# A change to a kernel

A Trainium2 kernel in Tile for eight cores. Each change is traced through the code before it is run; then its result is given, and at the end why.

## The inputs

From the reference program:

~~~python
D_MODEL = 1024
BATCH = 1
SEQ = 4096
DEPTH = 1
N_META = 16
LRU_WIDTH = 1024
LRU_HEADS = 8
LRU_BLOCK = LRU_WIDTH // LRU_HEADS
CONV_WIDTH = 4
LRU_C = 8.0
RET_HEADS = 8
RET_QK_DIM = 64
RET_V_DIM = 128
RET_QK_WIDTH = RET_HEADS * RET_QK_DIM
RET_WIDTH = RET_HEADS * RET_V_DIM
CHUNK = 128
ROPE_BASE = 10000.0
MIX_WIDTH = LRU_WIDTH + RET_WIDTH
SPLIT_SIZES = (LRU_WIDTH, LRU_WIDTH, RET_QK_WIDTH, RET_QK_WIDTH, RET_WIDTH, RET_WIDTH)
IN_WIDTH = sum(SPLIT_SIZES)
EPS = 1e-6
kernel_name = 'hymba_style_rglru_retention_hybrid'
_first_inputs = setup_float32
_narrow_inputs = setup_float32
~~~

The reference program's inputs, by name, type and shape, before any split over the cores:

~~~text
x: bfloat16 [1, 4096, 1024]
meta_tokens: bfloat16 [16, 1024]
norm_gain: bfloat16 [1, 1024]
w_in: bfloat16 [1, 1024, 5120]
conv_w: bfloat16 [1, 4, 1024]
conv_b: bfloat16 [1, 1024]
w_rg: bfloat16 [1, 8, 128, 128]
b_rg: bfloat16 [1, 1024]
w_ig: bfloat16 [1, 8, 128, 128]
b_ig: bfloat16 [1, 1024]
lru_lambda: bfloat16 [1, 1024]
ret_norm_gain: bfloat16 [1, 1024]
w_out: bfloat16 [1, 2048, 1024]
final_norm_gain: bfloat16 [1024]
~~~

## The kernel

This version passes the check below. Parts that the changes do not touch are left out, as marked.

~~~python
import numpy as np
import ml_dtypes
import concourse.bass as bass
import concourse.tile as tile
from concourse import mybir
from concourse.kernels.custom_comms.operand import get_peer_info
from concourse.libnrt import PhysicalAddress, logical_to_physical_core_id
F32 = mybir.dt.float32
BF = mybir.dt.bfloat16
ACT = mybir.ActivationFunctionType
ALU = mybir.AluOpType
GROUPS = [list(range(8))]
NT = 528
PRE = 16
EPS = 1e-6
SET_EXP = "exp_and_others"
SET_LN = "natural_log_exp_and_others"
SET_SQRT = "sqrt_and_others"
SET_SILU = "silu_and_others"
C_LX, C_LG, C_Q, C_K, C_V, C_RG = 0, 1024, 2048, 2560, 3072, 4096
def input_shard_spec():
    return {}
def _tables():
# ... lines 24 to 69 left out
    return cb, cs, cf, wd.astype(ml_dtypes.bfloat16)
def _peer0(arm):
    base = arm.logical - arm.logical % 8
    return PhysicalAddress.from_phys(
        logical_to_physical_core_id(base, arm.node_id_4), node_id=arm.node_id_4
    )
def kernel(tc: tile.TileContext, ins: dict, outs: list) -> None:
    nc = tc.nc
    PE, DVE, SC, PL, SP = nc.tensor, nc.vector, nc.scalar, nc.gpsimd, nc.sync
# ... lines 79 to 86 left out
    with ExitStack() as es:
# ... lines 88 to 90 left out
        drp = es.enter_context(tc.tile_pool(name="drp", bufs=1, space=bass.MemoryType.DRAM))
# ... lines 92 to 95 left out
        pid = SP.partition_id()
        cb = cst.tile([128, 4096], BF, name="cb")
        ident = cst.tile([128, 128], BF, name="ident")
        maskb = cb[:].rearrange("p (n j a c) -> p n a j c", n=4, j=4, a=2)
        cs = cst.tile([128, 2, NT], BF, name="cs")
        cf = cst.tile([128, 251], F32, name="cf")
# ... lines 102 to 108 left out
        xs = big.tile([128, 4, 1024], BF, name="xs")
        fg = cst.tile([128, 1024], BF, name="fg")
        wd = big.tile([128, 28, 128], BF, name="wd")
        with tc.sbuf_pool(name="st", bufs=1) as st:
            warm = st.tile([128, 512], BF, name="warm")
            DVE.memset(warm[:], 0.0)
            wps = psB.tile([128, 512], F32, name="wps", tag="B")
            for n in range(13):
                PE.matmul(wps[:], warm[:, 0:128], warm[:], start=True, stop=True)
            vrowN = st.tile([8, 128], BF, name="vrowN")
            vrowA = cst.tile([72, 128], BF, name="vrowA")
            xp = st.tile([128, 128], BF, name="xp")
            mt = st.tile([128, 128], BF, name="mt")
            def vload(eng, dst, nm):
                eng.dma_start(out=dst, in_=ins[nm][0, :].rearrange("(t c) -> t c", c=128))
            def load_x(eng, reg, c):
                eng.dma_start(out=xs[:, c, :], in_=x[0, bass.ds(reg * 512 + c * 128, 128), :])
# ... lines 126 to 140 left out
            for n, nm in ((0, "conv_b"), (3, "lru_lambda"), (1, "b_rg"), (2, "b_ig"), (4, "ret_norm_gain")):
                vload(PL, vrowA[32 + n * 8 : 40 + n * 8, :], nm)
            def put_w(t, col, parts=1):
                n = 512 // parts
                for b in range(parts):
                    SP.dma_start(
                        out=t[:, :, b * n : (b + 1) * n],
                        in_=w_in[0, :, col + b * n : col + (b + 1) * n].rearrange("(k p) c -> p k c", p=128),
                    )
            def load_w(col, name, parts=1, hold=False):
                t = wp.tile([128, 8, 512], BF, name=name, tag="w")
                if not hold:
                    put_w(t, col, parts)
                return t
            w_lx = [load_w(C_LX, "wlx0", 2)]
            w_k = load_w(C_K, "wk")
            wg = big.tile([128, 2, 8, 128], BF, name="wg")
# ... lines 158 to 171 left out
            for e in range(2):
                for hf in range(2):
                    t = wp.tile([128, 8, 512], BF, name=f"wo{e}{hf}", tag="w")
# ... lines 175 to 181 left out
            vec = cst.tile([128, 10, 8], F32, name="vec")
            cw = [vec[:, n, :] for n in range(4)]
            convb, lam, rgain, gain = vec[:, 4, :], vec[:, 7, :], vec[:, 8, :], vec[:, 9, :]
            hb = cst.tile([128, 2, 8], F32, name="hb")
            uT = big.tile([128, 8, NT], BF, name="uT")
            xpre = st.tile([128, 128], BF, name="xpre")
            ss = st.tile([128, 5], F32, name="ss")
            rs = st.tile([128, 5], F32, name="rs")
            def sumsq(c, eng):
                src, w = (xs[:, c], 1024) if c < 4 else (xpre[:], 128)
                junk = st.tile([128, 1024], BF, name=f"junk{eng}")
                if eng == 0:
                    SC.activation(junk[:, 0:w], src, ACT.Square, accum_out=ss[:, c : c + 1])
                else:
                    DVE.scalar_tensor_tensor(
                        junk[:, 0:w], src, 1.0, src, ALU.mult, ALU.mult, accum_out=ss[:, c : c + 1]
                    )
            def rstd(c0, c1, src=None):
                SC.activation(
                    rs[:, c0:c1], ss[:, c0:c1] if src is None else src, ACT.Ln, scale=1.0 / 1024, bias=EPS
                )
                SC.activation(rs[:, c0:c1], rs[:, c0:c1], ACT.Exp, scale=-0.5)
            dg = st.tile([128, 5, 128], BF, name="dg")
            tps = {}
            def warmup(n):
                for _ in range(n):
                    PE.matmul(wps[:], warm[:, 0:128], warm[:], start=True, stop=True)
            def diag(c):
                DVE.tensor_scalar(dg[:, c, :], ident[:], rs[:, c : c + 1], None, ALU.mult)
            def norm_t(c):
                for b in range(2):
                    tp = psB.tile([128, 4, 128], F32, name="tp", tag="B")
                    for k in range(4):
                        f = b * 512 + k * 128
                        PE.matmul(
                            tp[:, k, :], xs[:, c, f : f + 128], dg[:, c, :], start=True, stop=True,
                            skip_group_check=True,
                        )
                    tps[c, b] = tp
            def norm_e(c, b, eng):
# ... lines 222 to 229 left out
                else:
                    for k in range(4):
                        SC.activation(
                            uT[:, b * 4 + k, c0 : c0 + 128], tps[c, b][:, k, :], ACT.Copy,
                            scale=gain[:, b * 4 + k : b * 4 + k + 1],
                        )
            order = tc.manual_schedule(engines={mybir.EngineType.Activation})
            order.__enter__()
            with tc.manual_schedule(engines={mybir.EngineType.DVE}):
# ... lines 239 to 241 left out
                vps = psA.tile([128, 80], BF, name="vps", tag="A")
                PE.transpose(vps[:, 0:8], vrowN[:], ident[:8, :8])
                warmup(2)
                diag(0)
# ... lines 246 to 250 left out
                norm_t(1)
                DVE.tensor_scalar(xpre[:], xp[:], nflg, None, ALU.mult)
                DVE.scalar_tensor_tensor(xpre[:], mt[:], flg, xpre[:], ALU.mult, ALU.add)
                sumsq(4, 1)
                rsp = psA.tile([128, 1], F32, name="rsp", tag="A")
                PE.matmul(rsp[:], rowsum, ss[:, 4:5], start=True, stop=True)
                warmup(3)
                norm_e(0, 0, 1)
                rstd(4, 5, rsp[:])
                diag(4)
                tpp = psA.tile([128, 128], F32, name="tpp", tag="A")
                PE.matmul(tpp[:], xpre[:], dg[:, 4, :], start=True, stop=True)
                warmup(2)
                norm_e(1, 0, 0)
# ... lines 265 to 282 left out
        kT = big.tile([128, 4, NT], BF, name="kT")
        qT = big.tile([128, 4, 512], BF, name="qT")
        vv = [big.tile([128, 1024], BF, name=f"v{c}") for c in range(4)]
        vm = big.tile([16, 1024], BF, name="vm")
        kt = [big.tile([128, 512], BF, name=f"kt{c}") for c in range(4)]
        ktm = big.tile([16, 512], BF, name="ktm")
        Tc = [big.tile([128, 4, 128], BF, name=f"Tc{c}") for c in range(4)]
        Sall = big.tile([128, 8, 512], BF, name="Sall")
        Sloc = big.tile([128, 512], BF, name="Sloc")
        Ub = [big.tile([128, 4, 128], BF, name=f"Ub{c}") for c in range(4)]
        Lall = big.tile([128, 8, 16], F32, name="Lall")
        Lloc = big.tile([128, 8, 2], F32, name="Lloc")
        hin = big.tile([128, 8], F32, name="hin")
        h15 = big.tile([128, 8], F32, name="h15")
        lq = es.enter_context(tc.sbuf_pool(name="lq", bufs=1))
        a_all = lq.tile([128, 8, NT], F32, name="a_all", tag="at")
        a_t = [a_all[:, j, :] for j in range(8)]
        ti = [lq.tile([128, NT], BF, name=f"ti{j}") for j in range(8)]
        xc = [lq.tile([128, NT], BF, name=f"xc{j}") for j in range(8)]
        b2 = [lq.tile([128, NT], BF, name=f"b2{j}") for j in range(8)]
        hy = [t[:, 0:512] for t in xc]
        lg = [t[:, 0:512] for t in b2]
        with tc.sbuf_pool(name="lru", bufs=1) as lp:
            swp = lp.tile([128, 4, NT], BF, name="swp")
            sums = lp.tile([128, 8], F32, name="sums")
            spre = lp.tile([128, 8], F32, name="spre")
            def half2(t):
                return t.rearrange("p (a n) -> p a n", a=2)
            def proj2(w, j, a_outer=False):
                ps = psA.tile([128, 2, 512], F32, name="ps2", tag="A")
                ka = [(k, a) for k in range(8) for a in range(2)]
                if a_outer:
                    ka.sort(key=lambda t: t[1])
                for k, a in ka:
                    if True:
                        PE.matmul(
                            ps[:, a, 0:264],
                            w[:, k, j * 128 : (j + 1) * 128],
# ... lines 321 to 325 left out
            def lru_front(j):
                ps = proj2(w_lx[j // 4], j % 4, j < 2)
                lx = lp.tile([128, 3 + NT], BF, name="lx", tag="lx", bufs=2)
                DVE.memset(lx[:, 0:3], 0.0)
                SC.activation(half2(lx[:, 3 : 3 + NT]), ps, ACT.Copy)
                cv = [lp.tile([128, NT], BF, name=f"cv{n}", bufs=2 if n == 3 else 1) for n in range(4)]
                DVE.tensor_scalar(cv[0][:], lx[:, 0:NT], cw[0][:, j : j + 1], None, ALU.mult)
                DVE.tensor_scalar(
                    cv[3][:], lx[:, 3 : 3 + NT], cw[3][:, j : j + 1], convb[:, j : j + 1], ALU.mult, ALU.add
                )
                for n in (2, 1):
                    DVE.tensor_scalar(cv[n][:], lx[:, n : n + NT], cw[n][:, j : j + 1], None, ALU.mult)
                DVE.tensor_tensor(cv[3][:], cv[3][:], cv[2][:], ALU.add)
                DVE.tensor_tensor(cv[1][:], cv[1][:], cv[0][:], ALU.add)
                DVE.tensor_tensor(xc[j][:], cv[3][:], cv[1][:], ALU.add)
            def lru_gates(j):
                gp = []
                for g in range(2):
                    ps = psA.tile([128, 2, 512], F32, name="ps2", tag="A")
                    for a in range(2):
                        PE.matmul(
                            ps[:, a, 0:264],
                            wg[:, g, j, :],
                            xc[j][:, a * 264 : (a + 1) * 264],
                            start=True,
                            stop=True,
                        )
                    gp.append(ps[:, :, 0:264])
                tr = lp.tile([128, NT], F32, name="tr", tag="tr", bufs=2)
                SC.activation(
                    half2(tr[:]), gp[0], ACT.Tanh, bias=hb[:, 0, j : j + 1], scale=0.5, accum_out=sums[:, j : j + 1]
                )
                SC.activation(half2(ti[j][:]), gp[1], ACT.Tanh, bias=hb[:, 1, j : j + 1], scale=0.5)
                SC.activation(a_t[j], tr[:], ACT.Exp, bias=nc4[:, j : j + 1], scale=nc4[:, j : j + 1])
                a2 = lp.tile([128, NT], F32, name="asq", tag="asq", bufs=2)
                PL.tensor_tensor(a2[:], a_t[j], a_t[j], ALU.mult)
                tl = lp.tile([128, NT], F32, name="tl", tag="tl", bufs=2)
                SC.activation(tl[:], tr[:], ACT.Tanh, bias=c4[:, j : j + 1], scale=c4[:, j : j + 1])
                DVE.tensor_reduce(spre[:, j : j + 1], tr[:, 0:PRE], mybir.AxisListType.X, ALU.add)
                DVE.scalar_tensor_tensor(b2[j][:], a2[:], 1.0, tl[:], ALU.add, ALU.mult)
                DVE.scalar_tensor_tensor(ti[j][:], ti[j][:], 1.0, xc[j][:], ALU.add, ALU.mult)
                PL.tensor_scalar(ti[j][:, 0:PRE], ti[j][:, 0:PRE], flg, None, ALU.mult)
            def rope(t, c0, n, j0):
                t = t[:, j0 : j0 + 2]
                sw = swp[:, j0 : j0 + 2, 0:n]
                for b in range(4):
                    s = b ^ 1
                    PL.dma_start(out=sw[b * 32 : b * 32 + 32], in_=t[s * 32 : s * 32 + 32])
                co = cs[:, 0:1, c0 : c0 + n].to_broadcast([128, 2, n])
                si = cs[:, 1:2, c0 : c0 + n].to_broadcast([128, 2, n])
                DVE.tensor_tensor(t, t, co, ALU.mult)
                DVE.tensor_tensor(sw, sw, si, ALU.mult)
                DVE.tensor_tensor(t, t, sw, ALU.add)
            def k_proj(j):
                ps = proj2(w_k, j)
                SC.activation(half2(kT[:, j, :]), ps, ACT.Copy)
            def v_proj(c):
                for a in range(2):
                    ps = psB.tile([128, 512], F32, name="psv1", tag="B")
                    for k in range(8):
                        PE.matmul(
                            ps[:],
                            uT[:, k, PRE + c * 128 : PRE + (c + 1) * 128],
                            w_v[a][:, k, :],
                            start=k == 0,
                            stop=k == 7,
                        )
                    SC.activation(vv[c][:, a * 512 : (a + 1) * 512], ps[:], ACT.Copy)
            def v_meta():
                psm = psB.tile([128, 8, 16], F32, name="psm", tag="B")
                for h in range(8):
                    for k in range(8):
                        PE.matmul(
                            psm[:, h, :],
                            w_v[h // 4][:, k, (h % 4) * 128 : (h % 4 + 1) * 128],
# ... lines 401 to 404 left out
                vmT = lp.tile([128, 8, 16], BF, name="vmT")
# ... lines 406 to 408 left out
            def v_meta_t():
                psv = psB.tile([16, 8, 128], BF, name="psv", tag="B")
                for h in range(8):
                    PE.transpose(psv[:, h, :], vmts[0][:, h, :], ident[:])
                SC.activation(vm[:], psv[:].rearrange("p h e -> p (h e)"), ACT.Copy)
            def k_tok(c):
                n = 128 if c < 4 else 16
                c0 = PRE + c * 128 if c < 4 else 0
                pk = psB.tile([128, 4, 128], BF, name="pk", tag="B")
                for j in range(4):
                    PE.transpose(pk[:n, j, :], kT[:, j, c0 : c0 + n], ident[:])
                dst = kt[c] if c < 4 else ktm
                dec = kdec[:, c, :] if c < 4 else mdec
                DVE.tensor_tensor(
                    dst[:].rearrange("p (h d) -> p h d", h=8),
                    pk[:n].rearrange("p j (a d) -> p (j a) d", a=2),
                    dec.unsqueeze(2).to_broadcast([n, 8, 64]),
                    ALU.mult,
                )
            def kv_step(c):
                if c == 0:
                    kvps.append(psB.tile([128, 4, 128], F32, name="pkv", tag="B"))
                ps = kvps[0]
                kt_, v_ = (ktm, vm) if c == 0 else (kt[c - 1], vv[c - 1])
                for j in range(4):
                    for hh in range(2):
                        h = 2 * j + hh
                        PE.matmul(
                            ps[hh * 64 : hh * 64 + 64, j, :],
                            kt_[:, h * 64 : h * 64 + 64],
                            v_[:, h * 128 : (h + 1) * 128],
                            start=c == 0 and j == 0,
                            stop=c == 4,
                            skip_group_check=True,
                        )
                if c < 4:
# ... lines 445 to 448 left out
            def q_proj(j):
                ps = psB.tile([128, 512], F32, name="psq", tag="B")
                for k in range(8):
                    PE.matmul(ps[:], w_q[:, k, j * 128 : (j + 1) * 128], uT[:, k, PRE:NT], start=k == 0, stop=k == 7)
                SC.activation(qT[:, j, :], ps[:], ACT.Copy)
            def u_state():
                ps = psB.tile([128, 4, 128], F32, name="pU", tag="B")
                for j in range(4):
                    for r in range(7):
                        PE.matmul(
                            ps[:, j, :],
                            wd[:, j * 7 + r, :],
                            Sall[:, r, j * 128 : (j + 1) * 128],
                            start=j == 0 and r == 0,
                            stop=r == 6,
                            skip_group_check=True,
                        )
                for c in range(4):
                    DVE.tensor_tensor(Ub[c][:], ps[:], Tc[c][:], ALU.add)
            vps2 = psB.tile([128, 72], BF, name="vps2", tag="B")
            PE.transpose(vps2[:], vrowA[:], ident[:72, :72])
            DVE.tensor_copy(vec[:, 0:9, :].rearrange("p a t -> p (a t)"), vps2[:])
            DVE.tensor_scalar(hb[:], vec[:, 5:7, :], 0.5, None, ALU.mult)
            lru_front(0)
            lru_front(1)
            c4 = cst.tile([128, 8], F32, name="c4")
            nc4 = cst.tile([128, 8], F32, name="nc4")
            sp1 = lp.tile([128, 4, 8], F32, name="sp1")
            al, e1, ln1, w1 = [sp1[:, n, :] for n in range(4)]
            DVE.tensor_scalar(al, lam, -1.0, None, ALU.mult)
            DVE.tensor_tensor(al, al, lam, ALU.max)
            SC.activation(e1, al, ACT.Exp, scale=-1.0)
            SC.activation(ln1, e1, ACT.Ln, bias=1.0)
            DVE.tensor_scalar(w1, e1, 1.0, -1.0, ALU.add, ALU.add)
            DVE.tensor_scalar(w1, w1, 1e-30, None, ALU.add)
            DVE.tensor_scalar(ln1, ln1, 1e-30, None, ALU.add)
            DVE.reciprocal(w1, w1)
            DVE.tensor_tensor(ln1, ln1, w1, ALU.mult)
            DVE.tensor_tensor(ln1, ln1, e1, ALU.mult)
            DVE.tensor_scalar(al, lam, -1.0, 0.0, ALU.mult, ALU.max)
            DVE.tensor_tensor(ln1, ln1, al, ALU.add)
            DVE.tensor_scalar(c4[:], ln1, 4.0, None, ALU.mult)
            DVE.tensor_scalar(nc4[:], ln1, -4.0, None, ALU.mult)
            SC.preload_act_table_set(SET_EXP)
            k_proj(0)
# ... lines 494 to 526 left out
            kv_step(4)
            with tc.collective(replica_groups=GROUPS, shared_outs=[Sall[:]], sems=1) as cc:
                inc = cc.remote_dma_broadcast_einops(Sall[:], Sloc[:], remote_sem=cc.sems[0], repeat="R p f -> S p R f")
                cc.wait_inc(cc.sems[0], inc, acquire=[Sall[:]])
            q_proj(0)
            lru_gates(7)
            q_proj(1)
            DVE.tensor_tensor(sums[:], sums[:], spre[:], ALU.subtract)
            DVE.scalar_tensor_tensor(sums[:], sums[:], 512.0, nc4[:], ALU.add, ALU.mult)
            SC.activation(Lloc[:, :, 0], sums[:], ACT.Exp)
            SC.preload_act_table_set(SET_SQRT)
            for j in range(8):
                SC.activation(b2[j][:], b2[j][:], ACT.Sqrt, scale=0.25)
                DVE.tensor_tensor(ti[j][:], b2[j][:], ti[j][:], ALU.mult)
                hs = lp.tile([128, NT], F32, name="hs", tag="tl", bufs=2)
                DVE.tensor_tensor_scan(hs[:], a_t[j], ti[j][:], 0.0, ALU.mult, ALU.add)
                PL.tensor_copy(Lloc[:, j, 1:2], hs[:, NT - 1 : NT])
                PL.tensor_copy(h15[:, j : j + 1], hs[:, PRE - 1 : PRE])
                if j == 0:
                    rope(qT[:], PRE, 512, 0)
# ... lines 547 to 550 left out
            rope(qT[:], PRE, 512, 2)
            with tc.collective(replica_groups=GROUPS, shared_outs=[Lall[:]], sems=1) as cc:
                inc = cc.remote_dma_broadcast_einops(
                    Lall[:], Lloc[:].rearrange("p t a -> p (t a)"), remote_sem=cc.sems[0], repeat="R p f -> S p R f"
                )
                cc.wait_inc(cc.sems[0], inc, acquire=[Lall[:]])
        SC.preload_act_table_set(SET_SILU)
        def gate(t, w2, j):
            ps = psB.tile([128, 512], F32, name="psg", tag="B")
            for k in range(8):
                PE.matmul(
                    ps[:],
                    w2[j // 4][:, k, (j % 4) * 128 : (j % 4 + 1) * 128],
                    uT[:, k, PRE:NT],
                    start=k == 0,
                    stop=k == 7,
                )
            SC.activation(t[j], ps[:], ACT.Silu)
            if t is not lg:
                PL.tensor_scalar(t[j], t[j], rgain[:, j : j + 1], None, ALU.mult)
        ps2.close()
        psC = ps1.enter_context(tc.psum_pool(name="psC", bufs=4))
        gath = [drp.tile([8, 128, 1024], BF, name=f"gath{c}") for c in range(2)]
        land = lq.tile([128, 8448], BF, name="land", tag="at")
        land3 = land[:, 0:8192].rearrange("p (r f) -> p r f", r=8)
        land2 = [wp.tile([128, 8, 512], BF, name=f"land2{a}", tag="w") for a in range(2)]
        with tc.sbuf_pool(name="op", bufs=2) as op:
            on_, yr, pss = {}, {}, {}
            rgt = op.tile([128, 8, 512], BF, name="rgt", bufs=1)
            rg = [rgt[:, j, :] for j in range(8)]
            def lru_tail():
                d0 = op.tile([128, 8, 7], F32, name="d0", bufs=1)
                d1 = op.tile([128, 8, 7], F32, name="d1", bufs=1)
                Lv = Lall[:, 0:7, :].rearrange("p r (t a) -> p t r a", a=2)
                def bc(v):
                    return v.unsqueeze(1).to_broadcast([128, 8, 7])
                DVE.tensor_tensor(d0[:], Lv[:, :, :, 0], bc(mA), ALU.mult)
                DVE.tensor_tensor(d0[:], d0[:], bc(nA), ALU.add)
                DVE.tensor_tensor(d1[:], Lv[:, :, :, 1], bc(mH), ALU.mult)
                d2 = op.tile([128, 8, 7], F32, name="d2", bufs=1)
                DVE.tensor_tensor_scan(
                    d2[:].rearrange("p t r -> p (t r)"),
                    d0[:].rearrange("p t r -> p (t r)"),
                    d1[:].rearrange("p t r -> p (t r)"),
                    0.0,
                    ALU.mult,
                    ALU.add,
                )
                DVE.tensor_tensor(hin[:], d2[:, :, 6], h15[:], ALU.add)
                for j in range(8):
                    DVE.tensor_tensor_scan(
                        hy[j], a_t[j][:, PRE:NT], ti[j][:, PRE:NT], hin[:, j : j + 1], ALU.mult, ALU.add
                    )
                    (DVE if j % 2 else PL).tensor_tensor(hy[j], hy[j], lg[j], ALU.mult)
            def att_s(c):
                pS = [psC.tile([128, 4, 128], F32, name="pS", tag="C") for _ in range(2)]
                for h in range(8):
                    j, hh = h // 2, h % 2
                    PE.matmul(
                        pS[hh][:, j, :],
                        kT[hh * 64 : hh * 64 + 64, j, PRE + c * 128 : PRE + (c + 1) * 128],
                        qT[hh * 64 : hh * 64 + 64, j, c * 128 : (c + 1) * 128],
                        start=True,
                        stop=True,
                    )
                sm = op.tile([128, 2, 4, 128], BF, name="sm")
# ... lines 617 to 621 left out
            def att_o(c, sm):
                pO = [psC.tile([128, 4, 128], F32, name="pO", tag="C") for _ in range(2)]
                for h in range(8):
                    j, hh = h // 2, h % 2
                    PE.matmul(
                        pO[hh][:, j, :],
                        sm[:, hh, j, :],
                        vv[c][:, h * 128 : (h + 1) * 128],
                        start=j == 0,
                        stop=False,
                        skip_group_check=True,
                    )
                for h in range(8):
                    j, hh = h // 2, h % 2
                    PE.matmul(
                        pO[hh][:, j, :],
                        qT[hh * 64 : hh * 64 + 64, j, c * 128 : (c + 1) * 128],
                        Ub[c][hh * 64 : hh * 64 + 64, j, :],
                        start=False,
                        stop=True,
                        skip_group_check=True,
                    )
                bs = op.tile([128, 8, 6], F32, name="bs")
                mv = op.tile([128, 8, 2], F32, name="mv")
                rsd = op.tile([128, 2, 8], F32, name="rsd")
                for h in range(8):
                    DVE.bn_stats(bs[:, h, :], pO[h % 2][:, h // 2, :])
                for h in range(8):
                    DVE.bn_aggr(mv[:, h, :], bs[:, h, :])
                DVE.tensor_tensor(rsd[:, 0, :], mv[:, :, 1], epsk[:, c, :], ALU.add)
                SC.activation(rsd[:, 0, :], rsd[:, 0, :], ACT.Ln)
                SC.activation(rsd[:, 0, :], rsd[:, 0, :], ACT.Exp, scale=-0.5)
                DVE.scalar_tensor_tensor(rsd[:, 1, :], mv[:, :, 0], -1.0, rsd[:, 0, :], ALU.mult, ALU.mult)
                on = [op.tile([128, 4, 128], BF, name=f"on{hh}") for hh in range(2)]
                for h in range(8):
                    if h % 2:
                        SC.activation(
                            on[h % 2][:, h // 2, :],
                            pO[h % 2][:, h // 2, :],
                            ACT.Identity,
                            scale=rsd[:, 0, h : h + 1],
                            bias=rsd[:, 1, h : h + 1],
                        )
                    else:
                        DVE.tensor_scalar(
# ... lines 667 to 670 left out
                            ALU.mult,
                            ALU.add,
                        )
                on_[c] = on
            def att_t(c):
                pT = psB.tile([128, 8, 128], BF, name="pT", tag="B")
                for h in range(8):
                    PE.transpose(pT[:, h, :], on_[c][h % 2][:, h // 2, :], ident[:])
                y = op.tile([128, 8, 128], BF, name="yr")
                DVE.tensor_tensor(y[:], pT[:], rgt[:, :, c * 128 : (c + 1) * 128], ALU.mult)
                yr[c] = y
            def out_l(c, a):
                pss.setdefault(c, [])
                for n0, n in [(0, 512)] if c < 3 or a == 0 else [(0, 256), (256, 256)]:
                    ps = psB.tile([128, n], F32, name="psO", tag="B")
                    for e in range(8):
                        PE.matmul(
                            ps[:],
                            hy[e][:, c * 128 : (c + 1) * 128],
                            w_o[a][:, e, n0 : n0 + n],
                            start=e == 0,
                            stop=False,
                            skip_group_check=True,
                        )
                    pss[c].append(ps)
            def out_r(c):
                hr = op.tile([128, 2, 512], F32, name="hr")
                hg = op.tile([128, 512], F32, name="hg", bufs=1)
                oo = op.tile([128, 512], BF, name="oo", bufs=1)
                sq = op.tile([128, 6], F32, name="sq")
                if c < 2:
                    ofull = op.tile([128, 1024], BF, name="of")
                    of = [ofull[:, 0:512], ofull[:, 512:1024]]
                elif c == 2:
                    of = [land2[a][:, 0, :] for a in range(2)]
                else:
                    ofull = land3[:, 0, :]
                    of = [ofull[:, 0:512], ofull[:, 512:1024]]
                fg2 = fg[:].rearrange("p (a n) -> p a n", a=2)
                parts = [(0, 0, 512), (1, 0, 512)] if c < 3 else [(0, 0, 512), (1, 0, 256), (1, 256, 256)]
                for i, (a, n0, n) in enumerate(parts):
                    sl = slice(n0, n0 + n)
                    for e in range(8):
                        PE.matmul(
                            pss[c][i][:], yr[c][:, e, :], w_o[2 + a][:, e, sl], start=False, stop=e == 7,
                            skip_group_check=True,
                        )
                    DVE.tensor_tensor(
                        hr[:, a, sl], pss[c][i][:], xs[:, c, a * 512 + n0 : a * 512 + n0 + n], ALU.add
                    )
                    SC.activation(oo[:, sl], hr[:, a, sl], ACT.Square, accum_out=sq[:, i : i + 1])
                    if i == 0:
                        (PL if c < 3 else DVE).tensor_tensor(hg[:], hr[:, 0], fg2[:, 0], ALU.mult)
                    else:
                        DVE.tensor_tensor(sq[:, 3 + i : 4 + i], sq[:, i : i + 1], sq[:, 0:1] if i == 1 else sq[:, 4:5], ALU.add)
                tot = sq[:, 2 + len(parts) : 3 + len(parts)]
                SC.activation(sq[:, 3:4], tot, ACT.Ln, scale=1.0 / 1024, bias=EPS)
                SC.activation(sq[:, 3:4], sq[:, 3:4], ACT.Exp, scale=-0.5)
                DVE.scalar_tensor_tensor(of[1], hr[:, 1], sq[:, 3:4], fg2[:, 1], ALU.mult, ALU.mult)
                SC.activation(of[0], hg[:], ACT.Copy, scale=sq[:, 3:4])
                send(c, of, ofull if c != 2 else None)
            def send(c, of, full):
                rows = out[0].rearrange("(r n p) f -> r n p f", r=8, n=4)[:, c]
                engs = {r: 8 if r < 4 else 4 for r in range(1, 8)}
                every = tuple(range(1, 8))
                if c < 2:
                    pieces = [(every, c, (lambda r: gath[c][r]), full[:], gath[c], lambda a, b: (rows[a:b], gath[c][a:b]))]
                elif c == 2:
                    pieces = [
                        (
                            every,
                            2 + a,
                            (lambda r, a=a: land2[a][:, r, :]),
                            of[a],
                            land2[a],
                            lambda s, e, a=a: (
                                rows[s:e, :, a * 512 : (a + 1) * 512].rearrange("r p f -> p r f"),
                                land2[a][:, s:e, :],
                            ),
                        )
                        for a in range(2)
                    ]
                else:
                    pieces = [
                        (
                            g,
                            4 + i,
                            (lambda r: land3[:, r, :]),
                            full,
                            land3[:, (0 if i == 0 else 4) : (4 if i == 0 else 8), :],
                            lambda s, e: (rows[s:e].rearrange("r p f -> p r f"), land3[:, s:e, :]),
                        )
                        for i, g in enumerate(((1, 2, 3), (4, 5, 6, 7)))
                    ]
                for arm in tc.SwitchCoreId([mybir.EngineType.Pool, mybir.EngineType.SP], n=256):
                    rank = arm.logical % 8
                    if rank:
                        peer = get_peer_info(arm.pa, _peer0(arm))
                        for group, sem, dst, src, _, _ in pieces:
                            if rank in group:
                                cc[0].remote_dma(
                                    dst(rank),
                                    src,
                                    remote_sem=cc[0].sems[sem],
                                    pid=peer.peer_pid,
                                    routing_id=peer.peer_routing_id,
                                    dma_engine_mask=_engines(rank, peer.peer_dma_mask),
                                )
                    else:
                        cc[0].wait_entry_barrier(synchronizes=[t if c == 3 else t[:] for _, _, _, _, t, _ in pieces])
                        if c < 2:
                            SP.dma_start(out=rows[0], in_=full[:])
                        for i, (group, sem, _, _, t, mv) in enumerate(pieces):
                            cc[0].wait_inc(cc[0].sems[sem], sum(engs[r] for r in group), acquire=[t if c == 3 else t[:]])
                            dst, src = mv(0 if c > 1 and group[0] == 1 else group[0], group[-1] + 1)
                            SP.dma_start(out=dst, in_=src)
            cc = [None]
            def exchange(outs_):
                ctx = tc.collective(replica_groups=GROUPS, shared_outs=outs_, sems=6)
                cc[0] = ctx.__enter__()
                return ctx
            sm = {}
            for j in range(8):
                gate(lg, w_lg, j)
            u_state()
            lru_tail()
            for j in range(4):
                gate(rg, w_rg, j)
            sm[0] = att_s(0)
            gate(rg, w_rg, 4)
            gate(rg, w_rg, 5)
            gate(rg, w_rg, 6)
            gate(rg, w_rg, 7)
            SC.preload_act_table_set(SET_LN)
            att_o(0, sm[0])
            sm[1] = att_s(1)
            out_l(0, 0)
            out_l(0, 1)
            att_t(0)
            att_o(1, sm[1])
            sm[2] = att_s(2)
            ctx = exchange([g[:] for g in gath] + [land2[0][:], land2[1][:], land[:]])
            out_r(0)
            for c in (1, 2):
                out_l(c, 0)
                att_t(c)
                att_o(c + 1, sm[c + 1])
                if c == 1:
                    sm[3] = att_s(3)
                out_l(c, 1)
                out_r(c)
            out_l(3, 0)
            att_t(3)
            out_l(3, 1)
            out_r(3)
            ctx.__exit__(None, None, None)
            order.__exit__(None, None, None)
def _engines(rank, mask):
    bits = [b for b in range(16) if mask >> b & 1]
    if rank < 4:
        want = bits[:8] if rank % 2 == 0 else bits[-8:]
    else:
        want = bits[:4] if rank % 2 == 0 else bits[-4:]
    return sum(1 << b for b in want)
~~~

## The check

Each version is built for the chip and then run in the instruction-level simulator with its race detector on. The run must end, and the outputs must be finite and agree with the reference within bounds. A version can fail by a data race, a semaphore race, a deadlock, NaN or inf, wrong values, a read of memory that it has not written, or a refusal by the build. The simulator fills memory that was never written with NaN and refuses most reads of bytes that still belong to an earlier tile. Tile gives a tile its slot at its first write; tiles of one tag take their slots in the order in which the code first writes them, while other ready work may be reordered; a deadlock over slots is found when the kernel is built.

## Change 1, to the kernel above

~~~diff
--- before.py
+++ after.py
@@ -572,7 +572,8 @@
         psC = ps1.enter_context(tc.psum_pool(name="psC", bufs=4))
         gath = [drp.tile([8, 128, 1024], BF, name=f"gath{c}") for c in range(2)]
         land = lq.tile([128, 8448], BF, name="land", tag="at")
-        land3 = land[:, 0:8192].rearrange("p (r f) -> p r f", r=8)
+        land3 = land[:, 0:8208].rearrange("p (r f) -> p r f", r=8)
+        rstd3 = [land3[:, r, 1024:1026].bitcast(F32) for r in range(8)]
         land2 = [wp.tile([128, 8, 512], BF, name=f"land2{a}", tag="w") for a in range(2)]
         with tc.sbuf_pool(name="op", bufs=2) as op:
             on_, yr, pss = {}, {}, {}
@@ -693,6 +694,14 @@
                             skip_group_check=True,
                         )
                     pss[c].append(ps)
+            fg2 = fg[:].rearrange("p (a n) -> p a n", a=2)
+            def out_mm(c, i, a, n0, n):
+                sl = slice(n0, n0 + n)
+                for e in range(8):
+                    PE.matmul(
+                        pss[c][i][:], yr[c][:, e, :], w_o[2 + a][:, e, sl], start=False, stop=e == 7,
+                        skip_group_check=True,
+                    )
             def out_r(c):
                 hr = op.tile([128, 2, 512], F32, name="hr")
                 hg = op.tile([128, 512], F32, name="hg", bufs=1)
@@ -703,39 +712,88 @@
                     of = [ofull[:, 0:512], ofull[:, 512:1024]]
                 elif c == 2:
                     of = [land2[a][:, 0, :] for a in range(2)]
-                else:
-                    ofull = land3[:, 0, :]
-                    of = [ofull[:, 0:512], ofull[:, 512:1024]]
-                fg2 = fg[:].rearrange("p (a n) -> p a n", a=2)
-                parts = [(0, 0, 512), (1, 0, 512)] if c < 3 else [(0, 0, 512), (1, 0, 256), (1, 256, 256)]
-                for i, (a, n0, n) in enumerate(parts):
-                    sl = slice(n0, n0 + n)
-                    for e in range(8):
-                        PE.matmul(
-                            pss[c][i][:], yr[c][:, e, :], w_o[2 + a][:, e, sl], start=False, stop=e == 7,
-                            skip_group_check=True,
-                        )
-                    DVE.tensor_tensor(
-                        hr[:, a, sl], pss[c][i][:], xs[:, c, a * 512 + n0 : a * 512 + n0 + n], ALU.add
-                    )
-                    SC.activation(oo[:, sl], hr[:, a, sl], ACT.Square, accum_out=sq[:, i : i + 1])
-                    if i == 0:
-                        (PL if c < 3 else DVE).tensor_tensor(hg[:], hr[:, 0], fg2[:, 0], ALU.mult)
-                    else:
-                        DVE.tensor_tensor(sq[:, 3 + i : 4 + i], sq[:, i : i + 1], sq[:, 0:1] if i == 1 else sq[:, 4:5], ALU.add)
-                tot = sq[:, 2 + len(parts) : 3 + len(parts)]
-                SC.activation(sq[:, 3:4], tot, ACT.Ln, scale=1.0 / 1024, bias=EPS)
+                for a in range(2):
+                    out_mm(c, a, a, 0, 512)
+                    DVE.tensor_tensor(hr[:, a], pss[c][a][:], xs[:, c, a * 512 : (a + 1) * 512], ALU.add)
+                    SC.activation(oo[:], hr[:, a], ACT.Square, accum_out=sq[:, a : a + 1])
+                    if a == 0:
+                        PL.tensor_tensor(hg[:], hr[:, 0], fg2[:, 0], ALU.mult)
+                        DVE.tensor_scalar(sq[:, 2:3], sq[:, 0:1], 1.0 / 1024, EPS, ALU.mult, ALU.add)
+                SC.activation(sq[:, 3:4], sq[:, 1:2], ACT.Ln, scale=1.0 / 1024, bias=sq[:, 2:3])
                 SC.activation(sq[:, 3:4], sq[:, 3:4], ACT.Exp, scale=-0.5)
                 DVE.scalar_tensor_tensor(of[1], hr[:, 1], sq[:, 3:4], fg2[:, 1], ALU.mult, ALU.mult)
                 SC.activation(of[0], hg[:], ACT.Copy, scale=sq[:, 3:4])
                 send(c, of, ofull if c != 2 else None)
+            def out_last():
+                c = 3
+                hr = op.tile([128, 2, 512], F32, name="hr")
+                oo = op.tile([128, 512], BF, name="oo", bufs=1)
+                sq = op.tile([128, 6], F32, name="sq")
+                mine = land3[:, 0, :]
+                for i, (a, n0, n) in enumerate([(0, 0, 512), (1, 0, 256), (1, 256, 256)]):
+                    out_mm(c, i, a, n0, n)
+                    f0 = a * 512 + n0
+                    h = hr[:, a, n0 : n0 + n]
+                    DVE.tensor_tensor(h, pss[c][i][:], xs[:, c, f0 : f0 + n], ALU.add)
+                    SC.activation(oo[:, n0 : n0 + n], h, ACT.Square, accum_out=sq[:, i : i + 1])
+                    if i < 2:
+                        DVE.tensor_tensor(mine[:, f0 : f0 + n], h, fg[:, f0 : f0 + n], ALU.mult)
+                    if i == 0:
+                        DVE.tensor_scalar(sq[:, 3:4], sq[:, 0:1], 1.0 / 1024, EPS, ALU.mult, ALU.add)
+                        send_a()
+                    if i == 1:
+                        DVE.scalar_tensor_tensor(
+                            sq[:, 4:5], sq[:, 1:2], 1.0 / 1024, sq[:, 3:4], ALU.mult, ALU.add
+                        )
+                DVE.tensor_tensor(mine[:, 768:1024], hr[:, 1, 256:512], fg[:, 768:1024], ALU.mult)
+                SC.activation(sq[:, 5:6], sq[:, 2:3], ACT.Ln, scale=1.0 / 1024, bias=sq[:, 4:5])
+                SC.activation(rstd3[0], sq[:, 5:6], ACT.Exp, scale=-0.5)
+                send_b()
+            def to0(arm, dst, src, sem):
+                rank = arm.logical % 8
+                peer = get_peer_info(arm.pa, _peer0(arm))
+                cc[0].remote_dma(
+                    dst,
+                    src,
+                    remote_sem=cc[0].sems[sem],
+                    pid=peer.peer_pid,
+                    routing_id=peer.peer_routing_id,
+                    dma_engine_mask=_engines(rank, peer.peer_dma_mask),
+                )
+            def send_a():
+                for arm in tc.SwitchCoreId([mybir.EngineType.Pool, mybir.EngineType.SP], n=256):
+                    rank = arm.logical % 8
+                    if rank:
+                        to0(arm, land3[:, rank, 0:512], land3[:, 0, 0:512], 4)
+                    else:
+                        cc[0].wait_entry_barrier(synchronizes=[land3[:, 1:8, 0:512]])
+                        cc[0].wait_inc(cc[0].sems[4], 40, acquire=[land3[:, 1:8, 0:512]])
+            def send_b():
+                rows = out[0].rearrange("(r n p) f -> r n p f", r=8, n=4)[:, 3]
+                E = mybir.EngineType
+                for arm in tc.SwitchCoreId([E.Pool, E.SP, E.DVE], n=256):
+                    rank = arm.logical % 8
+                    if rank:
+                        to0(arm, land3[:, rank, 512:1026], land3[:, 0, 512:1026], 5 if rank < 4 else 6)
+                    else:
+                        cc[0].wait_entry_barrier(synchronizes=[land3[:, 1:8, 512:1026]])
+                        for g, sem, inc in (((0,), 0, 0), ((1,), 5, 24), ((2, 3), 0, 0), ((4, 5), 6, 16), ((6, 7), 0, 0)):
+                            if inc:
+                                hi = 4 if sem == 5 else 8
+                                cc[0].wait_inc(cc[0].sems[sem], inc, acquire=[land3[:, g[0] : hi, 512:1026]])
+                            for r in g:
+                                DVE.tensor_scalar(land3[:, r, 0:1024], land3[:, r, 0:1024], rstd3[r], None, ALU.mult)
+                            e = g[-1] + 1
+                            SP.dma_start(
+                                out=rows[g[0] : e].rearrange("r p f -> p r f"), in_=land3[:, g[0] : e, 0:1024]
+                            )
             def send(c, of, full):
                 rows = out[0].rearrange("(r n p) f -> r n p f", r=8, n=4)[:, c]
                 engs = {r: 8 if r < 4 else 4 for r in range(1, 8)}
                 every = tuple(range(1, 8))
                 if c < 2:
                     pieces = [(every, c, (lambda r: gath[c][r]), full[:], gath[c], lambda a, b: (rows[a:b], gath[c][a:b]))]
-                elif c == 2:
+                else:
                     pieces = [
                         (
                             every,
@@ -749,18 +807,6 @@
                             ),
                         )
                         for a in range(2)
-                    ]
-                else:
-                    pieces = [
-                        (
-                            g,
-                            4 + i,
-                            (lambda r: land3[:, r, :]),
-                            full,
-                            land3[:, (0 if i == 0 else 4) : (4 if i == 0 else 8), :],
-                            lambda s, e: (rows[s:e].rearrange("r p f -> p r f"), land3[:, s:e, :]),
-                        )
-                        for i, g in enumerate(((1, 2, 3), (4, 5, 6, 7)))
                     ]
                 for arm in tc.SwitchCoreId([mybir.EngineType.Pool, mybir.EngineType.SP], n=256):
                     rank = arm.logical % 8
@@ -777,16 +823,16 @@
                                     dma_engine_mask=_engines(rank, peer.peer_dma_mask),
                                 )
                     else:
-                        cc[0].wait_entry_barrier(synchronizes=[t if c == 3 else t[:] for _, _, _, _, t, _ in pieces])
+                        cc[0].wait_entry_barrier(synchronizes=[t[:] for _, _, _, _, t, _ in pieces])
                         if c < 2:
                             SP.dma_start(out=rows[0], in_=full[:])
                         for i, (group, sem, _, _, t, mv) in enumerate(pieces):
-                            cc[0].wait_inc(cc[0].sems[sem], sum(engs[r] for r in group), acquire=[t if c == 3 else t[:]])
+                            cc[0].wait_inc(cc[0].sems[sem], sum(engs[r] for r in group), acquire=[t[:]])
                             dst, src = mv(0 if c > 1 and group[0] == 1 else group[0], group[-1] + 1)
                             SP.dma_start(out=dst, in_=src)
             cc = [None]
             def exchange(outs_):
-                ctx = tc.collective(replica_groups=GROUPS, shared_outs=outs_, sems=6)
+                ctx = tc.collective(replica_groups=GROUPS, shared_outs=outs_, sems=7)
                 cc[0] = ctx.__enter__()
                 return ctx
             sm = {}
@@ -822,7 +868,7 @@
             out_l(3, 0)
             att_t(3)
             out_l(3, 1)
-            out_r(3)
+            out_last()
             ctx.__exit__(None, None, None)
             order.__exit__(None, None, None)
 def _engines(rank, mask):
~~~

### Trace

1. The diff, in its order.
   - `land3` widens from 8 rows of 1024 bf16 to 8 rows of 1026 in `land` (tag "at"). `rstd3[r]` is an fp32 view of each row's last two elements.
   - `fg2` moves out of `out_r`, and `out_mm` is the matmul loop factored out.
   - `out_r` serves c = 0..2. `sq` column 2 becomes the second half's Ln bias.
   - `out_last` handles chunk 3 with `hr`, `oo`, `sq`, three `pss[3]` tiles and `land3` row 0.
   - `to0`, `send_a` (semaphore 4, columns 0:512) and `send_b` (semaphores 5 and 6, columns 512:1026, with DVE in the switch) are new.
   - `send` loses its c == 3 pieces and the acquire special case.
   - `sems` goes from 6 to 7, and the final call becomes `out_last()`.

2. Does the wider view fit? `land` is `[128, 8448]` bf16, 16896 bytes per partition. The view takes 8 × 1026 = 8208 elements, 16416 bytes. Row 7 ends at element 8208. `a_all` has 8 × 528 × 4 = 16896 bytes in the same tag, so the slot does not grow. `rstd3[r]` starts at byte 2052r + 2048: 2048 for r = 0, 8204 for r = 3, 16412 for r = 7. All are multiples of 4, as the Trainium skill's SBUF page requires of an fp32 operand.

3. Are the bytes of `land` still in use as `a_all`? The last readers of `a_t` are the scans in `lru_tail`, which comes before `exchange`. The first local write into `land` is in `out_last`, and `land[:]` remains in the shared outputs. Tile tracks the local release. For remote writes, `land[:]` in the shared outputs names every remote destination byte, the two extra elements included. No remote destination is omitted.

4. `out_r`, arithmetic. Trip a = 0 writes `sq[:,0:1]`, then DVE sets `sq[:,2:3]` = s0/1024 + EPS. Trip a = 1 writes `sq[:,1:2]`. Ln then computes log(s1/1024 + s0/1024 + EPS), and Exp with -0.5 gives the same inverse root as before. The bias is a [128,1] fp32 operand, a form the Trainium skill's ScalarE page allows. For c = 2, `ofull` is unset, but `ofull if c != 2 else None` does not evaluate it. `hg` is still written in trip 0, before the final Copy reads it.

5. `out_last`, by hand.
   - i = 0: matmuls into `pss[3][0]`, width 512; `h = hr[:,0,0:512]`; `sq0`; row 0 columns 0:512 = h·fg; `sq3` = s0/1024 + EPS; `send_a`.
   - i = 1: width 256, f0 = 512; `sq1`; columns 512:768; `sq4` = s1/1024 + `sq3`.
   - i = 2: width 256, f0 = 768; `sq2`. After the loop, columns 768:1024 come from `hr[:,1,256:512]`.

   Ln uses `sq2` with bias `sq4`, and Exp writes `rstd3[0]`. Each `sq` column has a writer before its reader. The three widths match the tiles that `out_l(3,0)` and `out_l(3,1)` append, 512, 256 and 256. The tile shapes for `hr`, `oo` and `sq` match those in `out_r`, so their tags keep their size.

6. Does row 0 change while a remote DMA reads it? On ranks 1 to 7, `send_a` reads columns 0:512, while later DVE writes touch 512:768 and 768:1024. The in-place scaling lies in the rank 0 arm only. `send_b` reads 512:1026, whose writers are the three products' last two and the ACT Exp; all precede it in the code and Tile orders the read behind them. Columns 1024:1026 are therefore written before they travel.

7. Semaphore counts. `_engines` gives 8 bits for ranks 1 to 3 and 4 for ranks 4 to 7. Semaphore 4 receives 3·8 + 4·4 = 40, and the wait is for 40. Semaphore 5 receives 24 from ranks 1 to 3; semaphore 6 receives 16 from ranks 4 to 7. The waits are 24 and 16. Each is the full total of one transfer per sender, so no partial set can satisfy it. Semaphores 0 and 1 serve `gath`, 2 and 3 serve `land2`, and index 6 exists with `sems=7`. The zero entries in the tuple of `send_b` issue no wait.

8. `send_b` on core 0, trip by trip.
   - g = (0,): DVE scales row 0 by `rstd3[0]`, both local; SP stores row 0.
   - g = (1,): acquire rows 1:4, columns 512:1026, then scale and store row 1.
   - g = (2,3): rows already acquired; `e` = 4, store rows 2:4.
   - g = (4,5): acquire rows 4:8, store 4:6.
   - g = (6,7): store 6:8.

   All eight output rows are covered once. Columns 0:512 were acquired in `send_a`, and each `rstd3[r]` lies inside the acquired 512:1026. The store depends on the DVE write through Tile, and DVE is listed in the switch.

9. Is the scaling legal? In and out are the same 1024 bf16 elements and the scalar is [128,1] fp32 at the same start partition. The Trainium skill's VectorE page warns of partial overlap in two-port modes; here source and destination coincide exactly, so no half reads displaced bytes. All inputs start in quadrant 0, so its two-input hang condition is not met either.

10. Can the wait inside `send_a` stop progress? Core 0's Pool may hold on semaphore 4 until every rank sends its first half. Those sends need only each rank's own i = 0 work and the entry barrier. Chunk 3 has no other Pool compute, since the `hg` product is gone, so PE, ACT and DVE on core 0 continue. The same program order holds on every core, and no sender waits for core 0's receipt before `send_b`. No cycle appears.

11. Does moving fp32 bits through a bf16 transfer damage them? Source and destination are the same dtype, so it is a copy. The low half of an fp32 value may look like a bf16 NaN, but every consumer reads it as fp32 through `rstd3`; the bf16 scaling stops at column 1024. The Trainium skill does not say that a plain copy interprets values. A checker that inspected copied values as bf16 would be unseen behaviour.

12. Precision: h·fg is rounded to bf16, then multiplied by rstd and rounded again. That is one more rounding of about 2^-9 relative on chunk 3, in a kernel whose stored output is already bf16. It is small.

13. Weighing: counts, byte ranges, arithmetic and coverage all agree. The riskiest new access is DVE's read of `rstd3[r]` and row r on core 0; `acquire=[land3[:, g[0] : hi, 512:1026]]`, with the earlier acquire of columns 0:512, closes it. The remaining doubts are the bf16 view of fp32 bits and the extra rounding. The forecast is a pass.

Verdict before the run: it passes the check (chance of passing: 77 in 100).

### Result

The version produced NaN or inf.

~~~text
concourse.bass_interp.WorkerFailure: Worker process crashed during simulation: 3 (exit code 1)
Worker 3 raised bass_rust.NonfiniteError: land_1220 has 2 nan elements, 0.0030398832684824903%
~~~

## Trying a fix

Worker 3 finds 2 NaN elements in `land_1220`, given as 0.00303988 percent. That is 2 / 65792, and 65792 = 128 × 514, the size of the `send_b` operand `land3[:, rank, 512:1026]` or its source. The ACT Exp writes a finite fp32 into `rstd3[0]`, but the added transfer names its two halves as bf16. A low half with bits 7 to 14 all set and a nonzero fraction reads as NaN, the case step 11 raised and dismissed. A repair can move the same bits under a type in which they are finite. An fp32 view of both operands does that: the range starts at even element 512 and holds 257 words. `send_a` and the stores carry only bf16 products. A second transfer for the statistic would also need new counts.

~~~diff
--- before.py
+++ after.py
@@ -775,5 +775,8 @@
                     rank = arm.logical % 8
                     if rank:
-                        to0(arm, land3[:, rank, 512:1026], land3[:, 0, 512:1026], 5 if rank < 4 else 6)
+                        to0(
+                            arm, land3[:, rank, 512:1026].bitcast(F32), land3[:, 0, 512:1026].bitcast(F32),
+                            5 if rank < 4 else 6,
+                        )
                     else:
                         cc[0].wait_entry_barrier(synchronizes=[land3[:, 1:8, 512:1026]])
~~~

The statistic is now tested as the fp32 number it is. A word of two products takes its exponent from its upper bf16, so finite products stay finite, and DVE still reads every product as bf16 when scaling. Bytes, engines and counts 24 and 16 are unchanged. The risks are a dtype objection to the view, a finiteness test behind the bf16 `acquire=` range, and a race or rounding excess that the crash hid. A pass is likelier. Chance of passing: 84 in 100.

The patched version passed the check.

The pass confirms that the bf16 naming of the fp32 statistic was the fault. It proves nothing about a chip, where the patched version was not run. The patch only quiets the check: the same bytes travel with the same counts 24 and 16. It gives up the separate bf16 test of each pair's lower element on this transfer. No other printed transfer carries `rstd3`, and the bf16 `acquire=` range passed unchanged.

## Why change 1 failed

The rule is read from the message's count: the simulator tests the elements that a transfer such as this one reads for finiteness, in the dtype of that access. Equal dtypes at both ends of a transfer do not help when the bits are not finite in that dtype.

Before the change, the rows of `land3` carried only bf16 products and the statistic stayed in the fp32 tile `sq`, so no access named half of an fp32 value.

On a chip only the checker objects: by the Trainium skill's DMA page a copy whose dtypes agree is no cast, and the fp32 bits were only ever consumed as fp32.

The trace in hindsight. Step 11 went wrong. It closed the matter with "every consumer reads it as fp32 through `rstd3`" and set a checker of copied values aside as "unseen behaviour". The transfer itself is a reader: `to0(arm, land3[:, rank, 512:1026], land3[:, 0, 512:1026], ...)` names bf16 elements 1024 and 1025. The check counts NaN met on the way as well as in an output. If the low bits are taken as evenly spread, about one low half in 256 has an all-ones exponent field, so over 128 partitions on each of seven senders a hit was very likely.

Step 10 is also wrong in saying that "Core 0's Pool may hold on semaphore 4". `wait_inc` here holds no engine; it orders later accesses of the acquired buffers. Its reason for chunk 3 having no other Pool compute, "since the `hg` product is gone", is off as well: by `(PL if c < 3 else DVE)` that product already ran on DVE for chunk 3 before the change. Its conclusion of no cycle is not disturbed. The extra rounding named in step 12 is also in the patched version, which passed with it.

To carry over. When a change packs fp32 bits into a bf16 tile through a bitcast and then moves them under the bf16 view, ask whether each half is finite as bf16, because the simulator tests the elements in the dtype of the access.
